# A change to a kernel

A Trainium2 kernel in Tile. Each change is traced through the code before it is run; then its result is given, and at the end why.

## The inputs

From the reference program:

~~~python
D_MODEL = 1024
BATCH = 1
SEQ = 256
DEPTH = 2
CHUNK = 64
Q_BLOCK = 128
N_EVEN = (DEPTH + 1) // 2
N_ODD = DEPTH // 2
DN_ALPHA = (2.0 * DEPTH) ** 0.25
DN_BETA = (8.0 * DEPTH) ** -0.25
LN_EPS = 1e-5
RMS_EPS = 1e-6
GLA_HEADS = 4
GLA_DK = 64
GLA_DV = 128
GLA_GATE_RANK = 16
GLA_TAU = 16.0
GLA_QK = GLA_HEADS * GLA_DK
GLA_V = GLA_HEADS * GLA_DV
GLA_SPLITS = (GLA_QK, GLA_QK, GLA_V, GLA_V, GLA_GATE_RANK)
GLA_IN = sum(GLA_SPLITS)
GLA_OFFSETS = tuple(int(o) for o in np.cumsum(GLA_SPLITS)[:-1])
RW_HEADS = 8
RW_N = 64
RW_W = RW_HEADS * RW_N
RW_DECAY_RANK = 64
RW_A_RANK = 64
RW_GATE_RANK = 160
RW_GN_EPS = 64e-5
RW_SPLITS = (RW_W, RW_W, RW_W, RW_DECAY_RANK, RW_A_RANK, RW_GATE_RANK)
RW_IN = sum(RW_SPLITS)
RW_OFFSETS = tuple(int(o) for o in np.cumsum(RW_SPLITS)[:-1])
EVEN_IN = GLA_IN + RW_IN
EVEN_MIX = GLA_V + RW_W
MLA_HEADS = 16
MLA_NOPE = 64
MLA_ROPE = 32
MLA_V = 64
MLA_Q_RANK = 768
MLA_KV_RANK = 256
MLA_MIX = MLA_HEADS * MLA_V
HEAD_DIM = 64
def setup_inputs(seed=0):
    out = dict(first_inputs(seed))
    for name, value in second_inputs(seed + 1).items():
        if name != "x":
            out[name + "_2"] = value
    return out
def setup_inputs(seed=0):
    import zlib
    import numpy as np
    out = dict(_drawn_inputs(seed))
    spreads = {}
    factors = {'gla_gate_w2': 3.734,
     'gla_gate_b': 8.0,
     'gla_norm_g': 8.0,
     'rwkv_w2': 3.457,
     'rwkv_a0': 7.562,
     'rwkv_k_k': 8.0,
     'rwkv_k_a': 8.0,
     'rwkv_r_k': 3.765,
     'rwkv_ln_g': 8.0,
     'rwkv_ln_b': 8.0,
     'mla_q_norm_g': 8.0,
     'mla_kv_norm_g': 8.0,
     'e_norm_2': 8.0,
     'e_qk_norm_2': 8.0,
     'e_sinks_2': 14.626,
     'e_mem_norm_2': 8.0,
     'o_norm_2': 7.483,
     'o_qk_norm_2': 8.0,
     'o_mem_norm_2': 8.0}
    for name, (base, spread) in spreads.items():
        noise = np.random.default_rng([zlib.crc32(name.encode()), seed]).standard_normal(out[name].shape)
        drawn = base * np.exp(spread * noise) if base else spread * noise
        out[name] = __import__('jax').numpy.asarray(drawn.astype(out[name].dtype))
    for name, factor in factors.items():
        out[name] = (out[name] * factor).astype(out[name].dtype)
    return out
~~~

## The kernel

This version passes the check below. Parts that the changes do not touch are left out, as marked.

~~~python
import heapq
import math
from contextlib import ExitStack
import numpy as np
import concourse.bass as bass
import concourse.tile as tile
from concourse import mybir
from concourse._compat import with_exitstack
F32 = mybir.dt.float32
F32R = mybir.dt.float32r
BF16 = mybir.dt.bfloat16
I32 = mybir.dt.int32
U16 = mybir.dt.uint16
AF = mybir.ActivationFunctionType
OP = mybir.AluOpType
AX = mybir.AxisListType.X
P = 128
D = 1024
S = 256
FH = 2816
ALPHA = math.sqrt(2.0)
# ... lines 22 to 25 left out
DECAY = math.exp(-0.5)
SLOPES = [2.0 ** (-8.0 * h / 12.0) for h in range(1, 13)]
INV_FREQ = [1.0, 0.5623413324356079, 0.3162277638912201, 0.17782793939113617, 0.10000000149011612, 0.05623413249850273,
# ... lines 29 to 33 left out
MARK = 0
WARMUP = 10
STEAL = {}
HOLD = 100.0
ASIDE = ()
HASTE = (0.0, 50.0)
FAST = (1, 1, 1)
AHEAD_OF = {"rk": -300.0, "rr": -100.0, "rv": 0.0}
GLUE = True
# ... lines 43 to 49 stand in the diff
WINDOW, RAISE, LOWER = 3413.0, 0.76, 0.40
KEEP, SPAN = 0.455, 1403.0
FILL = 0.776
TURN = 92.0
SLOTS = {"t2": (2048, 35), "t1": (1024, 12), "t05": (512, 8), "ts": (128, 22), "raw": (8192, 2),
         "w": (4096, 24), "ps": (2048, 8)}
class VT:
    def __init__(self, tag, group, words, dt, size, n):
        self.tag, self.group, self.words, self.dt, self.size, self.n = tag, group, words, dt, size, n
# ... lines 59 to 62 left out
class A:
# ... lines 64 to 72 left out
    def rearrange(self, pat, **kw):
        lhs, rhs = (_groups(x) for x in pat.split("->"))
        dims = []
        for g_, n in zip(lhs, self.sh.shape):
            known = [kw.get(x) for x in g_]
            if len(g_) == 1:
                known = [n]
            elif None in known:
                q = 1
                for x in known:
                    q *= x or 1
                known[known.index(None)] = n // q
            dims += known
        names = [x for g_ in lhs for x in g_]
        size = dict(zip(names, dims))
        assert names == [x for g_ in rhs for x in g_]
        out = []
        for g_ in rhs:
            q = 1
            for x in g_:
                q *= size[x]
            out.append(q)
        sh = self.sh.reshape(out)
        assert np.shares_memory(sh, self.sh)
        return self._v(sh, "rearrange", (pat,), kw)
# ... lines 98 to 103 left out
    def dt(self):
        for name, args, _ in reversed(self.path):
# ... lines 106 to 128 left out
def _groups(t):
    out, cur = [], None
    for w in t.replace("(", " ( ").replace(")", " ) ").split():
# ... lines 132 to 136 left out
        elif cur is not None:
# ... lines 138 to 149 left out
        self.plan, self.name = plan, name
# ... lines 151 to 156 left out
class Plan:
    def __init__(self):
        self.ops, self.tiles = [], []
        self.group = "m"
# ... lines 161 to 163 left out
    def tile(self, tag, words, dt, group=None):
        size = 2 if dt == BF16 else 4
        if (words, size) not in _base:
            _base[words, size] = np.empty((P, words), {2: np.int16, 4: np.int32}[size])
        vt = VT(tag, group or self.group, words, dt, size, len(self.tiles))
        self.tiles.append(vt)
        return A(vt, _base[words, size], ())
# ... lines 171 to 220 left out
    def schedule(self):
# ... lines 222 to 230 left out
        for tag, (_, n) in SLOTS.items():
# ... lines 232 to 321 left out
        while len(out) < n:
# ... lines 323 to 325 left out
            for e in ENG:
                while free_at[e] <= now and (avail[e] or e in STEAL):
# ... lines 328 to 401 left out
                    for vt in op.new:
                        for w in wait.pop((vt.tag, vt.group), []):
# ... lines 404 to 428 left out
        scale, bias = kw.get("scale"), kw.get("bias")
# ... lines 430 to 514 left out
def chunk(name, i, rows, segs, first=()):
    K, c = rows // P, sum(n for _, n in segs)
# ... lines 517 to 534 left out
def row_blocks(name, i, rows):
    K = rows // P
# ... lines 537 to 542 left out
WTS = dict(
    lr=chunk("even_w_in", 0, D, [(3088, 288), (1536, 16)], (1, 2)),
    rk=chunk("even_w_in", 0, D, [(2064, 512)]),
# ... lines 546 to 573 left out
for _name, _, _n in VECS:
# ... lines 575 to 606 left out
class Unit:
# ... lines 608 to 610 left out
    def ready(self, eng=None, fast=False):
# ... lines 612 to 614 left out
        src = self.load()
# ... lines 616 to 643 left out
        self.c, self.K, pieces = spec
# ... lines 645 to 657 left out
class G:
    def __init__(self, tc):
        self.tc, self.plan, self.nc_ = tc, Plan(), 0
        self.V, self.SC, self.PE, self.GP, self.SP = (Eng(self.plan, n) for n in ("vector", "scalar", "tensor", "gpsimd", "sync"))
    def C(self, shape, dt=F32):
        self.nc_ += 1
        n = 1
        for x in shape[1:]:
            n *= x
        return self.shaped(self.plan.tile(f"c{self.nc_}", n, dt), shape)
    def T(self, shape, dt=F32):
        e = 2 if dt == BF16 else 4
        n = 1
        for x in shape[1:]:
            n *= x
        tag = min((SLOTS[t][0], t) for t in ("ts", "t05", "t1", "t2") if SLOTS[t][0] >= n * e)[1]
        return self.shaped(self.plan.tile(tag, SLOTS[tag][0] // e, dt)[:, :n], shape)
    def T2(self, dt=F32, group=None):
        return f3(self.plan.tile("w", 1024, dt, group), 512)
# ... lines 677 to 682 left out
    def mm(self):
        return self.plan.tile("ps", 512, F32, self.plan.group + "mm")
    def ax(self):
        return self.plan.tile("ps", 512, F32)
    def emit(self, ctx):
# ... lines 688 to 694 left out
        for op in order:
            for vt in op.new:
                tag = vt.tag if vt.slot is None else f"{vt.tag}_{vt.slot}"
                vt.tile = (pp if vt.tag == "ps" else sb).tile([P, vt.words], vt.dt, tag=tag, name=f"v{vt.n}")
            r = getattr(getattr(nc, op.eng), op.meth)(*[real(x) for x in op.args], **{k: real(x) for k, x in op.kw.items()})
            if EMITTED is not None:
                EMITTED[r.ins.name] = op
EMITTED = None
def f3(ap, b):
    return ap.rearrange("p (a b) -> p a b", b=b)
def bc(ap, n):
    return ap.unsqueeze(2).broadcast_to([ap.shape[0], ap.shape[1], n])
# ... lines 707 to 709 left out
def kernel_body(ctx: ExitStack, tc: tile.TileContext, x, xturn, pos, cols, lowr, wall, mem, memturn, ln_g, ln_b,
# ... lines 711 to 713 left out
    V, SC, PE, GP, SP = g.V, g.SC, g.PE, g.GP, g.SP
    T, C, plan = g.T, g.C, g.plan
# ... lines 716 to 718 left out
    def mm3(o, a, b, first, last):
        PE.matmul(o, a[0], b[0], start=first, stop=False)
        PE.matmul(o, a[0], b[1], start=False, stop=False)
        PE.matmul(o, a[1], b[0], start=False, stop=last)
    def mm1(o, a, b, first=True, last=True):
        PE.matmul(o, a, b, start=first, stop=last)
    one = T([P, P])
    V.memset(one, 1.0)
    ps = g.ax()
    for _ in range(WARMUP):
        mm1(ps[:, 0:P], one, one)
    iq = T([P, P], I32)
    GP.iota(iq, pattern=[[1, P]], base=0, channel_multiplier=0)
    ip = T([P, P], I32)
    GP.iota(ip, pattern=[[0, P]], base=0, channel_multiplier=1)
    ident = C([P, P])
    V.tensor_tensor(ident, ip, iq, op=OP.is_equal)
    xs_ = [g.T2(F32R, "X") for _ in range(4)]
    xh, xl = [f3(a[:, 0], S) for a in xs_], [f3(a[:, 1], S) for a in xs_]
    chlr = Chunk(g, WTS["lr"], True)
    def turned(src, i, fine=False):
        t_ = T([P, 2, S])
        if fine:
            for j in range(2):
                SP.dma_start(t_[:, j], src[i, :, j])
                if j == 0:
                    chlr.units[0].load()
        else:
            SP.dma_start(t_, src[i])
        return t_
# ... lines 749 to 753 left out
    for i in range(4):
        for j in (slice(0, 1), slice(1, 2)) if i == 0 else (slice(0, 2),):
# ... lines 756 to 763 left out
    def x0t(k, t):
        a, b = x0(k)
        return a[:, t * P:(t + 1) * P], b[:, t * P:(t + 1) * P]
    cols_ = C([P, NCOL])
    SP.dma_start(cols_, cols)
    chrk = Chunk(g, WTS["rk"], True)
    for u in chrk.units[0:2]:
        u.load()
    posi = C([P, 2], I32)
# ... lines 773 to 815 stand in the diff
    V.tensor_tensor(xr, ip, iq, op=OP.bitwise_xor)
    ip64 = T([P, 64], I32)
    V.tensor_scalar(ip64, ip[:, 0:64], 63, None, op0=OP.bitwise_and)
    iq64 = iq[:, 0:64]
    m64 = T([P, 2, 64], BF16)
    V.tensor_tensor(m64[:, 0], iq64, ip64, op=OP.is_gt)
    V.tensor_tensor(m64[:, 1], iq64, ip64, op=OP.is_ge)
    own32 = T([P, 2, 32], BF16)
    xr64 = T([P, 64], I32)
    V.tensor_tensor(xr64, ip64, iq64, op=OP.bitwise_xor)
    V.tensor_scalar(own32.rearrange("p a b -> p (a b)"), xr64, 32.0, None, op0=OP.is_lt)
    ip32, xr32, sh32 = (T([P, 32], I32) for _ in range(3))
    iq32 = iq[:, 0:32]
    V.tensor_scalar(ip32, ip[:, 0:32], 31, None, op0=OP.bitwise_and)
    V.tensor_tensor(xr32, ip32, iq32, op=OP.bitwise_xor)
    id32, lo32, gt32 = (T([P, 32], BF16) for _ in range(3))
    V.tensor_tensor(gt32, iq32, ip32, op=OP.is_gt)
    V.tensor_tensor(id32, ip32, iq32, op=OP.is_equal)
    V.tensor_tensor(lo32, iq32, ip32, op=OP.is_lt)
    up32, lev32 = T([P, 5, 32], BF16), T([P, 5, 32], BF16)
    for s in range(5):
        V.tensor_scalar(sh32, xr32, s, None, op0=OP.logical_shift_right)
# ... lines 838 to 856 stand in the diff
    def form_a(outs, ch, eng=None, fast=False):
        for u in ch.units:
            u.ready(eng, fast)
            for k in u.ks:
                wh, wl = u.w(k)
                xhk, xlk = x0(k)
                for o, c0, m in outs:
                    PE.matmul(o, wh[:, c0:c0 + m], xhk, start=k == 0, stop=False)
                    PE.matmul(o, wh[:, c0:c0 + m], xlk, start=False, stop=False)
# ... lines 866 to 876 stand in the diff
    SPLIT = {"rk": (None, FAST[0]), "rr": (GP if FAST[1] > 1 else None, FAST[1]), "rv": (GP if FAST[2] > 1 else None, FAST[2])}
    pss = [g.mm() for _ in range(3)]
    form_a([(pss[0][:, 0:S], 0, P), (pss[1][:, 0:S], P, P), (pss[2][0:48, 0:S], 256, 48)], chlr)
    lr = shifted(pss[0:2], P, 12)
    gl2 = shifted(pss[2:3], 32, 14)
    glr = T([48, S])
    SC.activation(glr[32:48], pss[2][32:48, 0:S], AF.Copy)
    tw = T([64, S])
    SC.activation(tw, lr[0:64, 0], AF.Tanh)
# ... lines 886 to 889 left out
    V.tensor_scalar(sg1, sg1, 0.5, 0.5, op0=OP.mult, op1=OP.add)
    V.tensor_scalar(sg2, sg2, 0.5, 0.5, op0=OP.mult, op1=OP.add)
    half = C([P, 8])
    V.tensor_scalar(half, cl("w0", 0, 8), 0.5, None, op0=OP.mult)
    omka = C([P, 4])
    V.tensor_scalar(omka, cl("ka", 0, 4), -1.0, 1.0, op0=OP.mult, op1=OP.add)
    e0, e1, e2, av, bcs, bs = [], [], [], [], [], []
    for j in range(2):
        ps = g.ax()
        for d_ in range(2):
            mm1(ps[:, d_ * S:(d_ + 1) * S], w2a2[0:64, (2 * j + d_) * P:(2 * j + d_ + 1) * P], tw)
        th = T([P, 512])
        for d_ in range(2):
            SC.activation(th[:, d_ * S:(d_ + 1) * S], ps[:, d_ * S:(d_ + 1) * S], AF.Tanh, bias=half[:, 2 * j + d_:2 * j + d_ + 1], scale=0.5)
        ld = T([P, 512])
        SC.activation(ld, th, AF.Copy, scale=-0.5 * DECAY, bias=-0.5 * DECAY)
        b_ = T([P, 512])
        V.tensor_tensor_scan(b_, scan64, ld, 0.0, op0=OP.mult, op1=OP.add)
# ... lines 908 to 911 left out
        e0.append(T([P, 512])); e1.append(T([P, 512])); e2.append(T([P, 512]))
        SC.activation(e1[j], bcn, AF.Exp)
        SC.activation(e0[j], bex, AF.Exp)
        SC.activation(e2[j], bcn, AF.Exp, scale=-1.0)
        bcs.append(bcn)
        bs.append(b_)
        ps = g.ax()
        for d_ in range(2):
            mm1(ps[:, d_ * S:(d_ + 1) * S], w2a2[64:128, (2 * j + d_) * P:(2 * j + d_ + 1) * P], al)
        a_ = T([P, 512])
        for d_ in range(2):
            SC.activation(a_[:, d_ * S:(d_ + 1) * S], ps[:, d_ * S:(d_ + 1) * S], AF.Tanh, bias=half[:, 4 + 2 * j + d_:5 + 2 * j + d_], scale=0.5)
        SC.activation(a_, a_, AF.Copy, scale=0.5, bias=0.5)
        av.append(a_)
    esc = []
    for j in range(2):
        e_ = T([P, 2, 3])
        b4 = bs[j].rearrange("p (d c s) -> p d c s", d=2, c=4)
        c4 = bcs[j].rearrange("p (d c s) -> p d c s", d=2, c=4)
        V.tensor_add(e_, c4[:, :, 0:3, 63], b4[:, :, 1:4, 31])
        SC.activation(e_, e_, AF.Exp)
        esc.append(e_)
    def proj_a(name, mu):
        ch = chrk if name == "rk" else Chunk(g, WTS[name])
        pss = [g.mm() for _ in range(4)]
        form_a([(pss[i][:, 0:S], i * P, P) for i in range(4)], ch, *SPLIT[name])
        plan.prio = AHEAD_OF[name]
        return [shifted(pss[2 * j:2 * j + 2], P, mu + 2 * j) for j in range(2)]
    plan.group = "k"
    kf = proj_a("rk", 4)
    kk0 = []
    psn = g.ax()
    for j in range(2):
        q_, sq = T([P, 2, S]), T([P, 2, S])
# ... lines 946 to 965 stand in the diff
    ar, bk = [], []
    plan.prio = 0.0
# ... lines 968 to 998 stand in the diff
    plan.group = "m"
# ... lines 1000 to 1006 stand in the diff
        for d_ in range(2):
            o = psg[:, d_ * S:(d_ + 1) * S]
            mm1(o, g2t[:, (2 * j + d_) * P:(2 * j + d_ + 1) * P], sg1, True, False)
            mm1(o, g2u[0:32, (2 * j + d_) * P:(2 * j + d_ + 1) * P], sg2, False, True)
        q12 = g.T2()
        q1, q2 = f3(q12[:, 0], S), f3(q12[:, 1], S)
        for d_ in range(2):
            SC.activation(q1[:, d_], psg[:, d_ * S:(d_ + 1) * S], AF.Identity, scale=cl("lng", 2 * j + d_))
            V.scalar_tensor_tensor(q2[:, d_], bv[:, d_], cl("lnb", 2 * j + d_), psg[:, d_ * S:(d_ + 1) * S], op0=OP.add, op1=OP.mult)
        gg1.append(q1)
        gg2.append(q2)
    vu = []
    for cc in range(2):
        ps = g.ax()
        p4 = ps.rearrange("p (a h b) -> p a h b", a=4, h=2)
        for hp in range(4):
            PE.transpose(ps[:, hp * P:(hp + 1) * P], vf[hp // 2][:, hp % 2, cc * P:(cc + 1) * P], ident)
        w_ = g.plan.tile("w", 1024, F32)
        vu.append([w_[:, 512 * c:512 * c + 512].rearrange("p (h a b) -> p h a b", h=2, a=4) for c in range(2)])
        for c in range(2):
# ... lines 1027 to 1037 stand in the diff
    def rw_gram(c):
        m_ = []
        for h in range(2):
# ... lines 1041 to 1047 stand in the diff
        for h in range(2):
            for j in range(2):
                r_ = QS[h][j]
                GP.tensor_mul(tt[r_, 1], m_[h][r_, :, 0, 32 * j:32 * j + 32], bmid(up32[r_, 0], 4))
        GP.tensor_add(tt[:, 1], tt[:, 1], bmid(id32, 4))
        flip(tt[:, 0], tt[:, 1])
        btk = None
        if c < 3:
            btk = T([P, 2, 4, 64])
# ... lines 1057 to 1063 stand in the diff
        V.transpose(dst.rearrange("p a b -> p (a b)"), src.rearrange("p a b -> p (a b)"))
    def quarters():
        return [(hp, h, j) for hp in range(4) for h in range(2) for j in range(2)]
    def rw_level(q, s):
        tt = q["tt"]
        w_ = g.ax()[:, 0:P].rearrange("p (a b) -> p a b", b=32)
        for hp, h, j in quarters():
            r_ = QS[h][j]
            mm1(w_[r_, hp], q["m"][h][r_, hp, 0, 32 * j:32 * j + 32], tt[r_, 0, hp])
        wm = T([P, 4, 32])
        V.tensor_mul(wm, w_, bmid(lev32[:, s], 4))
        d_ = g.ax()[:, 0:P].rearrange("p (a b) -> p a b", b=32)
        for hp, h, j in quarters():
            r_ = QS[h][j]
            mm1(d_[r_, hp], wm[r_, hp], tt[r_, 1, hp])
# ... lines 1079 to 1082 left out
    def rw_last(q):
        tt = q["tt"]
        nn = T([P, 4, 2, 32])
        for hp in range(4):
            GP.tensor_mul(nn[:, hp], bmid(tt[:, 1, hp], 2), own32)
        w_ = g.ax()[:, 0:P].rearrange("p (a b) -> p a b", b=32)
        d_ = g.ax()[:, 0:P].rearrange("p (a b) -> p a b", b=32)
        for hp in range(4):
            for h in range(2):
                mm1(w_[QS[h][1], hp], q["m"][h][QS[h][0], hp, 0, 32:64], tt[QS[h][0], 0, hp])
        wm = T([P, 4, 32])
        for h in range(2):
            V.tensor_copy(wm[QS[h][1]], w_[QS[h][1]])
        for hp in range(4):
            for h in range(2):
                mm1(d_[QS[h][0], hp], wm[QS[h][1], hp], tt[QS[h][1], 1, hp])
# ... lines 1099 to 1101 left out
    def rw_step(q, c, z, yn):
        v_ = vu[c // 2][c % 2]
        p0 = g.ax()
        r0 = sl4(p0)
        for hp in range(4):
            for h in range(2):
                mm1(r0[XS[h], hp], q["m"][h][HS[h], hp, 0], v_[HS[h], h, hp], True, c == 0)
            if c:
                for h in range(2):
                    mm1(r0[XS[h], hp], blk(ar, 0, hp, c, HS[h]), z[HS[h], hp], False, True)
        r0s = T([P, 4, 64])
        SC.activation(r0s, r0, AF.Copy)
        p1 = g.ax()
        u_ = sl4(p1)
        for hp, h in PAIRS:
            mm1(u_[XS[h], hp], q["tt"][XS[h], hp], r0s[XS[h], hp])
# ... lines 1118 to 1120 left out
        if c < 3:
            pz = g.ax()
            z_ = sl4(pz)
            for hp, h in PAIRS:
                mm1(z_[HS[h], hp], q["btk"][:, h, hp], v_[:, h, hp])
            zn = T([P, 4, 64])
            src = z_
            if c:
                V.tensor_add(zn, z_, z)
                src = zn
            for j in range(2):
                V.tensor_mul(zn[:, 2 * j:2 * j + 2], src[:, 2 * j:2 * j + 2], bc(esc[j][:, :, c], 64))
        py = g.ax()
        y_ = sl4(py)
        for hp in range(4):
            for h in range(2):
                mm1(y_[HS[h], hp], q["m"][h][:, hp, 1], v_[:, h, hp], True, c == 0)
            if c:
                for h in range(2):
                    mm1(y_[HS[h], hp], blk(ar, 1, hp, c, HS[h]), z[HS[h], hp], False, True)
        st, mv = T([P, 4, 6]), T([P, 4, 2])
        for hp in range(4):
# ... lines 1143 to 1147 left out
        V.tensor_sub(yd, y_, bc(mv[:, :, 0], 64))
        for h in range(2):
            V.tensor_mul(yn[HS[c % 2], :, h], yd[HS[h]], bc(rs[HS[h]], 64))
        return zn
    oT = [[None, None] for _ in range(2)]
    def rwkv():
        z = None
        for c in range(4):
            plan.group = f"R{c}"
# ... lines 1157 to 1163 left out
            if c % 2:
                t = c // 2
                y4 = f3(g.ax(), P)
                for hp in range(4):
                    PE.transpose(y4[:, hp], yn[:, hp].rearrange("p a b -> p (a b)"), ident)
# ... lines 1169 to 1180 left out
    plan.group = "B"
# ... lines 1182 to 1184 left out
    def gla():
        qk = []
        plan.group = "Q"
        pss = [g.mm() for _ in range(4)]
        form_a([(pss[i][:, 0:S], i * P, P) for i in range(4)], chg)
        for j in range(2):
            t_ = T([P, 512])
# ... lines 1192 to 1194 left out
        plan.group = "B"
        ps = g.ax()
        for d_ in range(2):
            mm1(ps[:, d_ * S:(d_ + 1) * S], gw2[:, d_ * P:(d_ + 1) * P], glr[32:48])
        az, mn = T([P, 512]), T([P, 512])
        for d_ in range(2):
            s_ = slice(d_ * S, (d_ + 1) * S)
            SC.activation(az[:, s_], ps[:, s_], AF.Abs, bias=cl("gb", d_))
            V.tensor_scalar(mn[:, s_], ps[:, s_], cl("gb", d_), 0.0, op0=OP.add, op1=OP.min)
        SC.activation(az, az, AF.Exp, scale=-1.0)
        SC.activation(az, az, AF.Ln, bias=1.0)
# ... lines 1206 to 1208 left out
        V.tensor_tensor_scan(b_, scan128, la, 0.0, op0=OP.mult, op1=OP.add)
# ... lines 1210 to 1213 left out
        def blocks(qq, kk_, fn):
            pss = [quarter(g.ax()), quarter(g.ax())]
            for up in range(2):
                for t in range(2):
                    for hp in range(2):
                        for d_ in range(4):
                            us, c_ = HS[up], hp * S + t * P + 32 * d_
# ... lines 1221 to 1225 left out
        for s in range(7):
# ... lines 1227 to 1237 left out
            if s == 5:
# ... lines 1239 to 1241 left out
                for t in range(2):
                    for hp in range(2):
                        for d_ in range(2):
                            for up in range(2):
                                us, c_ = HS[up], hp * S + t * P + 64 * d_
                                mm1(pss[up][64 * d_:64 * d_ + 32, 2 * t + hp], ks[us, c_:c_ + 32], qs[us, c_ + 32:c_ + 64])
                for up in range(2):
                    for d_ in range(2):
                        r_ = slice(64 * d_, 64 * d_ + 32)
# ... lines 1251 to 1253 left out
            for t in range(2):
                for hp in range(2):
                    for up in range(2):
                        c_ = hp * S + t * P
# ... lines 1258 to 1261 left out
        for up in range(2):
            for d_ in range(4):
                r_ = slice(32 * d_, 32 * d_ + 32)
# ... lines 1265 to 1269 left out
        SC.activation(kx, kx, AF.Exp, scale=-1.0 / 16)
# ... lines 1271 to 1273 left out
        pss = [g.ax(), g.ax()]
        for hp in range(2):
# ... lines 1276 to 1279 left out
        plan.group = "C"
# ... lines 1281 to 1298 left out
        plan.group = "B"
        hg = C([P, 1])
        V.tensor_scalar(hg, cl("gn"), 0.5, None, op0=OP.mult)
        for t in range(2):
# ... lines 1303 to 1313 left out
            for hd in range(4):
                s_ = slice(hd * P, (hd + 1) * P)
                V.scalar_tensor_tensor(og[:, s_], po[:, s_], rs[:, hd:hd + 1], sg[t][:, s_], op0=OP.mult, op1=OP.mult)
            pt = g.ax()
            for hd in range(4):
                s_ = slice(hd * P, (hd + 1) * P)
# ... lines 1320 to 1336 left out
    V.tensor_tensor(up128, iq, ip, op=OP.is_ge)
# ... lines 1338 to 1342 left out
    V.tensor_tensor(df, ip, iq, op=OP.subtract)
# ... lines 1344 to 1348 left out
    for d_ in (dwin, dall):
# ... lines 1350 to 1359 left out
    s_ = T([P, 2, 12])
# ... lines 1361 to 1380 left out
    def halves_t(xs, gname=None):
        ts = []
        plan.prio = -HASTE[1]
# ... lines 1384 to 1386 left out
        plan.prio = 0.0
        return parts(ts)
    def sumsq(xs, scale=None):
# ... lines 1390 to 1400 left out
        SC.activation(sq, f3(ps, 64), AF.Square, scale=rst)
        ss = T([P, n])
        V.tensor_reduce(ss, sq, axis=AX, op=OP.add)
        rs = T([P, n])
        rstd_of(rs, ss, 1.0 / 64, EPS)
        V.tensor_scalar(rs, rs, rst, None, op0=OP.mult)
        V.tensor_mul(dst, f3(ps, 64), bc(rs, 64))
    def hat_t(hat, n, w, scale):
        ts = []
# ... lines 1410 to 1418 left out
    def pairs_t(hat, n, scale, hi, lo=None):
        h2 = hat.rearrange("p a b -> p (a b)")
        for p0 in range(0, n // 2, 4):
# ... lines 1422 to 1426 left out
            h_ = hi[:, p0:p0 + m]
# ... lines 1428 to 1430 left out
    def dots(t, jobs, q, k, stop=True):
        for a, b in ((0, 0),) if t == 0 else ((0, 0), (0, 1), (1, 0)):
            for o, h, kp in jobs:
                hs = HS[h % 2]
                q_, k_ = (q, k) if t == 0 else (q[a], k[b])
# ... lines 1436 to 1461 left out
    def attend(nh, scores, vals, uns, sm, sink=None, rows=False):
        nb = len(vals)
# ... lines 1464 to 1466 left out
        if rows:
            rounds = [[slice(h0 + u, min(h0 + 2 * hb, nh), 2) for u in range(2)] for h0 in range(0, nh, 2 * hb)]
        else:
            rounds = [[slice(h0, min(h0 + hb, nh))] for h0 in range(0, nh, hb)]
        def points(sls):
            pss = [g.ax() for _ in sls]
            jobs = [[(h, ps[:, i * nk:(i + 1) * nk]) for i, h in enumerate(range(nh)[sl])] for sl, ps in zip(sls, pss)]
# ... lines 1474 to 1476 left out
        def weights(sl, ps):
# ... lines 1478 to 1482 left out
            if sink is not None:
                V.scalar_tensor_tensor(nm, sink[:, sl], -1.0, nm, op0=OP.mult, op1=OP.min)
            pr = T([P, n, nk])
            if sm is None:
                su = T([P, n])
                for i, h in enumerate(heads):
                    SC.activation(pr[:, i], p3[:, i], AF.Exp, bias=nm[:, i:i + 1], accum_out=su[:, i:i + 1])
                V.reciprocal(su, su)
                for i in range(n):
                    GP.tensor_scalar(pr[:, i], pr[:, i], su[:, i:i + 1], 1.0, op0=OP.mult, op1=OP.mult)
                return pr
            for i, h in enumerate(heads):
                SC.activation(pr[:, i], p3[:, i], AF.Exp, bias=nm[:, i:i + 1], accum_out=sm[:, h:h + 1])
            if sink is not None:
# ... lines 1497 to 1500 left out
            return pr
        pts = {}
        def turn(sl, pr, on_scalar):
            heads = range(nh)[sl]
            n = len(heads)
            pt = g.ax()
            for i in range(n):
                for j in range(nb):
                    o = (i * nb + j) * P
                    PE.transpose(pt[:, o:o + P], pr[:, i, j * P:(j + 1) * P], ident)
            pT = T([P, n, nk])
            if on_scalar:
                SC.activation(pT, f3(pt[:, 0:n * nk], nk), AF.Copy)
            else:
                V.tensor_copy(pT, f3(pt[:, 0:n * nk], nk))
            for i, h in enumerate(heads):
                pts[h] = pT[:, i]
        def values(first, last):
            for h0 in range(first, last, 2):
                for j, v in enumerate(vals):
                    for u in range(2):
                        mm1(pv[64 * u:64 * u + 64, h0 // 2], v(h0 + u), pts[h0 + u][:, j * P:(j + 1) * P], j == 0, j == nb - 1)
            if last == nh:
                o = 0
                for un in uns:
                    ul = None
                    if sm is None:
# ... lines 1528 to 1530 left out
                    if ul is not None:
                        V.tensor_sub(ul, pv[:, o:o + m], un.bitcast(F32))
                    o += m
        todo = later.setdefault(plan.group, [])
        k = 0
        for r in rounds:
            pss = points(r)
            for i, sl in enumerate(r):
                pr = weights(sl, pss[i])
                last = i == len(r) - 1
                def step(sl=sl, pr=pr, k=k, last=last, r=r):
                    turn(sl, pr, k % 2)
# ... lines 1543 to 1549 left out
    def weighted_t(w, un):
        pt = g.ax()
        for i in range(4):
            PE.transpose(pt[:, i * P:(i + 1) * P], w[:, i * P:(i + 1) * P], ident)
# ... lines 1554 to 1560 left out
    def memory():
        rst = []
        for t in range(2):
            mt = [T([P, 512]) for _ in range(2)]
            for h in range(2):
                SP.dma_start(mt[h], mem[0, t * P:(t + 1) * P, h * 512:(h + 1) * 512])
            rs = C([P, 1])
            rstd_of(rs, sumsq(mt), 1.0 / D, EPS)
            rst.append(rs)
        for name, gname, w, kc in (("e", "emem", "me", COL["eqk"] + 5), ("o", "omem", "mo", COL["oqk"] + 3)):
            ch = Chunk(g, WTS[w])
            mv = T([P, 2, 256])
            mk = [T([P, 2, 2, P], F32R) for _ in range(2)]
            pss = [g.mm(), g.mm()]
            for i, u in enumerate(ch.units):
# ... lines 1576 to 1578 left out
                for j in range(2):
                    gc = cl(gname, 2 * i + j)
                    SC.activation(oh[:, j], raw[:, j], AF.Identity, scale=gc)
                    V.scalar_tensor_tensor(ol[:, j], raw[:, j], gc, oh[:, j].bitcast(F32), op0=OP.mult, op1=OP.subtract)
                for t in range(2):
                    s_ = slice(t * P, (t + 1) * P)
                    for j in range(2):
                        mm3(pss[t], (oh[:, j, s_], ol[:, j, s_]), u.w(2 * i + j), i == j == 0, i == 3 and j == 1)
            for t in range(2):
                SC.activation(mv[:, t], pss[t][:, 256:512], AF.Identity, scale=rst[t])
                hat = T([P, 4, 64])
# ... lines 1590 to 1595 stand in the diff
        a, b = T([P, n, 16, 2]), T([P, n, 16, 2])
        a3, b3 = a.rearrange("p n i j -> p n (i j)"), b.rearrange("p n i j -> p n (i j)")
        V.tensor_mul(a3, src, bmid(cs[t][:, 0], n))
        V.tensor_mul(b3, src, bmid(cs[t][:, 1], n))
        d4 = dst.rearrange("p n (i j) -> p n i j", j=2)
        V.tensor_add(d4[:, :, :, 0], a[:, :, :, 0], b[:, :, :, 1])
        V.tensor_add(d4[:, :, :, 1], a[:, :, :, 1], b[:, :, :, 0])
    lngb = {}
    def ln_tiles(i, j, mark):
        if (i, j) not in lngb:
            r = []
            for src in (ln_g, ln_b):
                t_ = g.T2(group="ln")
                for h in range(2):
                    GP.dma_start(t_[:, h], src[i, j, h * 512:(h + 1) * 512].partition_broadcast(P)).wait_for(mark)
                    r.append(t_[:, h])
# ... lines 1612 to 1619 left out
    def colproj(xT, chs, evac, first=0, slow=None):
        for ci, ch in enumerate(chs, first):
            ps = g.mm()
            for i, u in enumerate(ch.units):
                u.ready(GP if (slow, ci, i) in ASIDE else None)
                for k in u.ks:
                    mm3(ps[:, 0:ch.c], xT(k), u.w(k), k == 0, k == ch.K - 1)
                yield
            evac(ci, ps)
    def rowproj(aT, units, pss, after=None):
        n = len(units)
        for k, u in enumerate(units):
            u.ready()
            wh, wl = u.w(k)
            for h in range(2):
                s_ = slice(512 * h, 512 * h + 512)
                o = len(plan.ops)
                mm3(pss[h], aT(k), (wh[:, s_], wl[:, s_]), k == 0, k == n - 1)
# ... lines 1638 to 1640 left out
    def layernorm(pss, xs, gb):
        plan.prio = -HASTE[0]
        st, mv = T([P, 2, 6]), T([P, 2])
        rs = [T([P, 512]) for _ in range(2)]
        for h in range(2):
            V.scalar_tensor_tensor(rs[h], xs[h], ALPHA, pss[h], op0=OP.mult, op1=OP.add)
# ... lines 1647 to 1650 left out
        for h in range(2):
            V.scalar_tensor_tensor(rs[h], rs[h], mv[:, 0:1], gb[h], op0=OP.subtract, op1=OP.mult)
        for h in range(2):
            V.scalar_tensor_tensor(rs[h], rs[h], rd, gb[2 + h], op0=OP.mult, op1=OP.add)
        plan.prio = 0.0
        return rs
    def pairs(t, xs, both):
        if not both:
            both += [(f3(g.plan.tile("w", 1024, F32R, "x"), S), f3(g.plan.tile("w", 1024, F32R, "x"), S)) for _ in range(2)]
        s_ = slice(t * P, (t + 1) * P)
        plan.prio = -HASTE[1]
        for h in range(2):
            split_t(lambda i: xs[h][:, i * P:(i + 1) * P], dst=[both[h][u][:, :, s_] for u in range(2)])
        plan.prio = 0.0
        return parts(both)
    def ffn(t, xs, i):
# ... lines 1667 to 1671 left out
        s_ = slice(t * P, (t + 1) * P)
        own = fs.setdefault(t, [])
        def evac(ci, ps):
            tg, u1 = T([P, 256]), T([P, 256])
            SC.activation(tg, ps[:, 0:256], AF.Tanh, scale=0.5)
            V.scalar_tensor_tensor(u1, tg, 1.0, ps[:, 0:256], op0=OP.add, op1=OP.mult)
# ... lines 1678 to 1682 left out
        yield from colproj(lambda k: tuple(a[:, s_] for a in x2(k)), mine, evac, slow=i)
# ... lines 1684 to 1687 left out
        else:
            hs = fs["h"] = []
            for ch in gu[n_own:]:
                ch.ready()
                oh, ol = T([P, 2, S], F32R), T([P, 2, S], F32R)
                for i in range(2):
# ... lines 1694 to 1700 left out
                    V.scalar_tensor_tensor(u1, u1, 1.0, ps[:, 0], op0=OP.add, op1=OP.mult)
# ... lines 1702 to 1704 left out
                hs.append((oh, ol))
                yield
            fs["n"] = 3
            for _ in range(LAG):
                yield
        def hT(k):
            if k < 2 * n_own:
                return tuple(a[:, k % 4] for a in own[k // 4])
            return tuple(a[:, k % 2, s_] for a in fs["h"][k // 2 - n_own])
        pss = [g.mm(), g.mm()]
# ... lines 1715 to 1718 left out
    def mla(t, xT):
        st = {}
        khat = T([P, 32])
        def evac_in(ci, ps):
            if ci == 0:
# ... lines 1724 to 1726 left out
                c_ = T([P, 256])
# ... lines 1728 to 1730 left out
            else:
                c_ = T([P, 384])
# ... lines 1733 to 1735 left out
                if ci == 2:
# ... lines 1737 to 1739 left out
                    ts = []
# ... lines 1741 to 1776 left out
        pss = [g.mm(), g.mm()]
        yield from rowproj(parts(yts), wts["o1"], pss, plan.ops[st["mark"]] if MARK else None)
        return pss
    def gated(t, xs, gname, chs, evac_qkv, nq, wo, leave=None):
# ... lines 1781 to 1783 left out
        GP.tensor_scalar(hr, rs, 0.5, None, op0=OP.mult)
# ... lines 1785 to 1810 left out
        for _ in wo:
# ... lines 1812 to 1815 left out
        for h, a, n in ((0, 0, 512), (1, 0, 256), (1, 256, 256)):
            c_ = slice(512 * h + a, 512 * h + a + n)
# ... lines 1818 to 1830 left out
    def biased(q, k, slopes, dist, t, kp=lambda h: h // 2):
# ... lines 1832 to 1866 left out
    def odd(t, xs):
# ... lines 1868 to 1872 left out
        def attend_c(h0, n, un, sm):
            def scores(jobs):
                k = st["k", (h0 + jobs[0][0]) // 4]
                dots(t, [(o, h, (h0 + h) % 4 // 2) for h, o in jobs], st["q", h0], k, False)
                for h, o in jobs:
                    hs = HS[h % 2]
# ... lines 1879 to 1883 left out
        def evac(ci, ps, rs, un, sm):
            if ci == 0:
# ... lines 1886 to 1901 left out
                n_ = T([P, 2, 64], F32R)
# ... lines 1903 to 1936 left out
        plan.group = str(t)
        pss = [g.mm(), g.mm()]
# ... lines 1939 to 1945 left out
        pss = yield from ffn(t, xs, 0)
# ... lines 1947 to 1951 left out
        pss = yield from mla(t, halves_t(xs))
# ... lines 1953 to 1956 left out
        pss = yield from ffn(t, xs, 1)
# ... lines 1958 to 1996 left out
~~~

## The check

Each version is built for the chip and then run in the instruction-level simulator with its race detector on. The run must end, and the outputs must be finite and agree with the reference within bounds. A version can fail by a data race, a semaphore race, a deadlock, NaN or inf, wrong values, a read of memory that it has not written, or a refusal by the build. The simulator fills memory that was never written with NaN and refuses most reads of bytes that still belong to an earlier tile. Tile gives a tile its slot at its first write; tiles of one tag take their slots in the order in which the code first writes them, while other ready work may be reordered; a deadlock over slots is found when the kernel is built. The race detector takes semaphore waits and drains, with what follows from them, as order. Queue order serves between TensorE's matmuls and transposes, except in the row-tile case below; on another engine it does not order a compute instruction's write after an earlier compute instruction's read, whatever the distance. It also counts as data races, when nothing orders them, two engines on one PSUM bank and 32-partition quadrant, reads included; two matmuls from different row tiles of one tiling mode into one bank and quadrant; and two Pool instructions in which different Q7 cores both read or both write the same 16 partitions, the cores being counted from each operand's start partition. A wait on an engine's compute instruction covers its earlier compute instructions. Most reads of SBUF or PSUM bytes last written under another tensor's name are refused, padding included.

## Change 1, to the kernel above

~~~diff
--- before.py
+++ after.py
@@ -43,7 +43,7 @@
 AHEAD = 1
 ACROSS = True
 SHARE = 2
-SIDE = (0.437, 0.619)
+SIDE = (-0.05, 0.2)
 ORDER = {"t2": [("k", 11), ("v", 3), ("m", 13), ("Q", 2), ("R0", 8), ("B", 0), ("C", 0), ("R2", 3), ("R3", 0), ("R1", 3), ("M", 10), ("0", 3)], "w": [("X", 4), ("m", 8), ("x", 4, "m")], "ps": [("m", 1), ("mmm", 3), ("kmm", 4), ("Qmm", 2), ("k", 1), ("vmm", 3), ("R0", 1), ("R1", 1), ("R2", 0), ("B", 1), ("R3", 1), ("Bmm", 0), ("Cmm", 0), ("M", 1), ("Mmm", 3)]}
 CAP = {("ps", "mmm"): 8, ("ps", "R0"): 1, ("ps", "R1"): 3, ("ps", "R2"): 3, ("ps", "R3"): 2, ("ps", "Bmm"): 3, ("ps", "B"): 3, ("ps", "Cmm"): 2, ("ps", "Mmm"): 2, ("ps", "M"): 1}
 TABLES = {AF.Exp: 0, AF.Tanh: 0, AF.Ln: 5, AF.Sin: 9}
@@ -773,43 +773,19 @@
     SP.dma_start(posi, pos)
     posf = C([P, 2])
     V.tensor_copy(posf, posi)
-    invf = C([P, 16])
-    for i, f in enumerate(INV_FREQ):
-        GP.memset(invf[:, i:i + 1], f)
-    cs = []
-    TWO_PI = 2.0 * math.pi
-    C1 = 6.28125
-    C2 = float(int((TWO_PI - C1) * 2 ** 22)) / 2 ** 22
-    C3 = TWO_PI - C1 - C2
-    MAGIC = 12582912.0
-    for t in range(2):
-        ang, n_ = T([P, 16]), T([P, 16])
-        r_ = T([P, 2, 16])
-        V.tensor_scalar(ang, invf, posf[:, t:t + 1], None, op0=OP.mult)
-        V.tensor_scalar(n_, ang, 1.0 / TWO_PI, MAGIC, op0=OP.mult, op1=OP.add)
-        V.tensor_scalar(n_, n_, MAGIC, None, op0=OP.subtract)
-        s_ = r_[:, 1]
-        V.scalar_tensor_tensor(s_, n_, -C1, ang, op0=OP.mult, op1=OP.add)
-        V.scalar_tensor_tensor(s_, n_, -C2, s_, op0=OP.mult, op1=OP.add)
-        V.scalar_tensor_tensor(s_, n_, -C3, s_, op0=OP.mult, op1=OP.add)
-        c_ = r_[:, 0]
-        V.tensor_scalar(c_, s_, math.pi / 2, None, op0=OP.add)
-        V.tensor_scalar(n_, c_, math.pi, -TWO_PI, op0=OP.is_gt, op1=OP.mult)
-        V.tensor_add(c_, c_, n_)
-        V.tensor_scalar(r_, r_, 3.1415925, -3.1415925, op0=OP.min, op1=OP.max)
-        sc_ = T([P, 2, 16])
-        SC.activation(sc_, r_, AF.Sin)
-        w_ = C([P, 2, 32])
-        V.tensor_copy(f3(w_[:, 0], 2), bc(sc_[:, 0], 2))
-        V.tensor_copy(f3(w_[:, 1], 2)[:, :, 0], sc_[:, 1])
-        V.tensor_scalar(f3(w_[:, 1], 2)[:, :, 1], sc_[:, 1], -1.0, None, op0=OP.mult)
-        cs.append(w_)
     w2a2, g2t, g2u = (T([P, 512]) for _ in range(3))
     for i, t_ in enumerate((w2a2, g2t, g2u)):
         SP.dma_start(t_[0:(P, P, 48)[i]], lowr[i, 0:(P, P, 48)[i]])
     gw2 = g2u[32:48, 0:256]
     def cl(name, i=0, n=1, p=P):
         return cols_[0:p, COL[name] + i:COL[name] + i + n]
+    scan64 = T([P, 512])
+    GP.memset(scan64, 1.0)
+    GP.memset(f3(scan64, 64)[:, :, 0:1], 0.0)
+    scan128 = T([P, 512])
+    GP.memset(scan128, 1.0)
+    GP.memset(f3(scan128, 128)[:, :, 0:1], 0.0)
+    plan.group = "K"
     gt = C([P, P])
     V.tensor_tensor(gt, iq, ip, op=OP.is_gt)
     xr = T([P, P], I32)
@@ -838,19 +814,14 @@
         V.scalar_tensor_tensor(up32[:, s], sh32, 1.0, gt32, op0=OP.is_equal, op1=OP.mult)
         if s:
             V.scalar_tensor_tensor(lev32[:, s], sh32, 1.0, lo32, op0=OP.is_equal, op1=OP.mult)
-    scan64 = T([P, 512])
-    GP.memset(scan64, 1.0)
-    GP.memset(f3(scan64, 64)[:, :, 0:1], 0.0)
-    scan128 = T([P, 512])
-    GP.memset(scan128, 1.0)
-    GP.memset(f3(scan128, 128)[:, :, 0:1], 0.0)
     bones = T([P, P])
     V.tensor_scalar(bones, xr, 64.0, None, op0=OP.is_lt)
     ind2 = C([P, 2])
     V.tensor_copy(ind2, f3(bones, 64)[:, :, 0])
+    plan.group = "m"
     def rstd_of(dst, src, mul, eps):
         tmp = T(list(dst.shape))
-        GP.tensor_scalar(tmp, src, mul, eps, op0=OP.mult, op1=OP.add)
+        V.tensor_scalar(tmp, src, mul, eps, op0=OP.mult, op1=OP.add)
         GP.tensor_tensor(dst, tmp, mhalf[0:dst.shape[0], 0:dst.shape[1]], op=OP.pow)
     mhalf = C([P, 32])
     GP.memset(mhalf, -0.5)
@@ -866,11 +837,10 @@
                     PE.matmul(o, wl[:, c0:c0 + m], xhk, start=False, stop=k == 7)
     def shifted(pss, m, mu):
         nb = len(pss)
-        d, r_ = T([m, nb, S]), T([m, nb, S])
+        d = T([m, nb, S])
         for j in range(nb):
             SC.activation(d[:, j], pss[j][0:m, 0:S], AF.Identity, scale=omu[0:m, mu + j:mu + j + 1])
-            SC.activation(r_[:, j], pss[j][0:m, 0:S], AF.Identity, scale=cl("mu", mu + j, p=m))
-        GP.tensor_add(d[:, :, 1:S], d[:, :, 1:S], r_[:, :, 0:S - 1])
+            V.scalar_tensor_tensor(d[:, j, 1:S], pss[j][0:m, 0:S - 1], cl("mu", mu + j, p=m), d[:, j, 1:S], op0=OP.mult, op1=OP.add)
         return d
     omu = C([P, 15])
     V.tensor_scalar(omu, cl("mu", 0, 15), -1.0, 1.0, op0=OP.mult, op1=OP.add)
@@ -946,20 +916,20 @@
         for d_ in range(2):
             SC.activation(sq[:, d_], kf[j][:, d_], AF.Square, scale=cl("kk", 2 * j + d_))
         for d_ in range(2):
-            GP.tensor_scalar(q_[:, d_], kf[j][:, d_], cl("kk", 2 * j + d_), 1.0, op0=OP.mult, op1=OP.mult)
-        for d_ in range(2):
-            for t in range(2):
+            SC.activation(q_[:, d_], kf[j][:, d_], AF.Identity, scale=cl("kk", 2 * j + d_))
+        for t in range(2):
+            for d_ in range(2):
                 o = t * 8 + 2 * (2 * j + d_)
                 mm1(psn[:, o:o + 2], sq[:, d_, t * P:(t + 1) * P], ind2)
         kk0.append(q_)
     nrm = T([P, 16])
     V.tensor_scalar(nrm, psn[:, 0:16], 1e-24, None, op0=OP.max)
-    rn = T([P, 16])
-    GP.tensor_tensor(rn, nrm, mhalf[:, 0:16], op=OP.pow)
     rnb = []
     for t in range(2):
+        rn = T([P, 8])
+        GP.tensor_tensor(rn, nrm[:, 8 * t:8 * t + 8], mhalf[:, 0:8], op=OP.pow)
         r_ = T([P, 8, 64])
-        V.tensor_copy(r_, bc(rn[:, 8 * t:8 * t + 8], 64))
+        V.tensor_copy(r_, bc(rn, 64))
         rnb.append(r_.rearrange("p a b -> p (a b)"))
     plan.prio, plan.group = 0.0, "m"
     rf = proj_a("rr", 0)
@@ -968,31 +938,37 @@
     HS = (slice(0, 64), slice(64, 128))
     XS = (HS[1], HS[0])
     QS = [[slice(x.start + 32 * j, x.start + 32 * j + 32) for j in range(2)] for x in XS]
-    prs = []
+    kp0, prs = [], [T([P, 2, S]) for _ in range(2)]
     for j in range(2):
-        ps = g.ax()
-        for d_ in range(2):
-            for t in range(2):
-                PE.transpose(ps[:, d_ * S + t * P:d_ * S + (t + 1) * P], rnb[t][:, (2 * j + d_) * P:(2 * j + d_ + 1) * P], ident)
-        kkn = T([P, 512])
-        V.tensor_mul(kkn, kk0[j].rearrange("p a b -> p (a b)"), ps)
-        ar.append(g.T2())
-        bk.append(g.plan.tile("w", 1024, F32).rearrange("p (c i a) -> p c i a", i=2, a=64))
-        V.scalar_tensor_tensor(ar[j][:, 0], kkn, -1.0, e0[j], op0=OP.mult, op1=OP.mult)
-        V.tensor_mul(kkn, kkn, av[j])
-        for h in range(2):
-            V.tensor_mul(bk[j][HS[h], :, 1 - h], f3(kkn, 64)[HS[h]], f3(e2[j], 64)[HS[h]])
         kp = T([P, 2, S])
         for d_ in range(2):
             SC.activation(kp[:, d_], av[j][:, d_ * S:(d_ + 1) * S], AF.Identity, scale=cl("ka", 2 * j + d_), bias=omka[:, 2 * j + d_:2 * j + d_ + 1])
-        V.tensor_mul(kp, kp, kf[j])
-        for h in range(2):
-            V.tensor_mul(bk[j][HS[h], :, h], kp.rearrange("p a (c b) -> p (a c) b", b=64)[HS[h]], f3(e2[j], 64)[HS[h]])
-        V.tensor_mul(ar[j][:, 1], rf[j].rearrange("p a b -> p (a b)"), e1[j])
-        pr = T([P, 2, S])
-        for d_ in range(2):
-            V.scalar_tensor_tensor(pr[:, d_], rf[j][:, d_], cl("rk", 2 * j + d_), kp[:, d_], op0=OP.mult, op1=OP.mult)
-        prs.append(pr)
+        kp0.append(kp)
+    for t in range(2):
+        s_ = slice(t * P, (t + 1) * P)
+        ps = f3(g.ax(), P)
+        for i in range(4):
+            PE.transpose(ps[:, i], rnb[t][:, i * P:(i + 1) * P], ident)
+        ar.append(g.plan.tile("w", 1024, F32).rearrange("p (i a b) -> p i a b", i=2, a=4))
+        bk.append(g.plan.tile("w", 1024, F32).rearrange("p (h c i a) -> p h c i a", h=4, c=2, i=2))
+        for j in range(2):
+            h_ = slice(2 * j, 2 * j + 2)
+            turn = lambda a: f3(a, S)[:, :, s_]
+            c4 = lambda a: a.rearrange("p h (c a) -> p h c a", c=2)
+            kkn = T([P, 2, P])
+            V.tensor_mul(kkn, kk0[j][:, :, s_], ps[:, h_])
+            V.scalar_tensor_tensor(ar[t][:, 0, h_], kkn, -1.0, turn(e0[j]), op0=OP.mult, op1=OP.mult)
+            V.tensor_mul(kkn, kkn, turn(av[j]))
+            kp = T([P, 2, P])
+            V.tensor_mul(kp, kp0[j][:, :, s_], kf[j][:, :, s_])
+            for h in range(2):
+                V.tensor_mul(bk[t][HS[h], h_, :, 1 - h], c4(kkn)[HS[h]], c4(turn(e2[j]))[HS[h]])
+                V.tensor_mul(bk[t][HS[h], h_, :, h], c4(kp)[HS[h]], c4(turn(e2[j]))[HS[h]])
+            V.tensor_mul(ar[t][:, 1, h_], rf[j][:, :, s_], turn(e1[j]))
+            V.tensor_mul(prs[j][:, :, s_], rf[j][:, :, s_], kp)
+    brk = T([P, 4, P])
+    for i in range(4):
+        SC.activation(brk[:, i], bones, AF.Identity, scale=cl("rk", i))
     plan.group = "v"
     vf = proj_a("rv", 8)
     plan.prio = 0.0
@@ -1000,7 +976,8 @@
     gg1, gg2 = [], []
     for j in range(2):
         psb = g.ax()
-        mm1(psb, bones, prs[j].rearrange("p a b -> p (a b)"))
+        for d_ in range(2):
+            mm1(psb[:, d_ * S:(d_ + 1) * S], brk[:, 2 * j + d_], prs[j][:, d_])
         bv = T([P, 2, S])
         V.tensor_mul(bv, f3(psb, S), vf[j])
         psg = g.ax()
@@ -1027,11 +1004,9 @@
             for h in range(2):
                 SC.activation(vu[cc][c][HS[h], h], p4[HS[c], :, h], AF.Copy)
     def blk(ts, i, hp, c, hs):
-        o = (hp % 2) * S + c * 64
-        return ts[hp // 2][hs, i, o:o + 64]
-    def kb(hp, c, hs, i=None):
-        t_ = bk[hp // 2][hs, (hp % 2) * 4 + c]
-        return t_.rearrange("p i a -> p (i a)") if i is None else t_[:, i]
+        return ts[c // 2][hs, i, hp, 64 * (c % 2):64 * (c % 2) + 64]
+    def kb(hp, c, h):
+        return bk[c // 2][HS[h], hp, c % 2].rearrange("p i a -> p (i a)")
     PAIRS = [(hp, h) for hp in range(4) for h in range(2)]
     def sl4(ps, o=0):
         return ps[:, o:o + 256].rearrange("p (a b) -> p a b", b=64)
@@ -1041,7 +1016,7 @@
             pa = g.ax()
             p4 = pa.rearrange("p (a b c) -> p a b c", a=4, b=2)
             for hp in range(4):
-                mm1(p4[:, hp], kb(hp, c, HS[h]), blk(ar, slice(0, 2), hp, c, HS[h]))
+                mm1(p4[:, hp], kb(hp, c, h), blk(ar, slice(0, 2), hp, c, HS[h]))
             m_.append(T([P, 4, 2, 64]))
             V.tensor_mul(m_[h], p4, m64.unsqueeze(1).broadcast_to([P, 4, 2, 64]))
         tt = T([P, 2, 4, 32])
@@ -1057,7 +1032,7 @@
             for h in range(2):
                 t_ = sl4(g.ax())
                 for hp in range(4):
-                    PE.transpose(t_[:, hp], kb(hp, c, HS[h]), ident[HS[h], HS[h]])
+                    PE.transpose(t_[:, hp], kb(hp, c, h), ident[HS[h], HS[h]])
                 SC.activation(btk[:, h], t_, AF.Copy)
         return dict(m=m_, tt=tt, btk=btk)
     def flip(dst, src):
@@ -1590,6 +1565,39 @@
                 head_rms(pss[t][:, 0:256], 4, rst[t], hat)
                 pairs_t(hat, 4, cols_[:, kc:kc + 1], *[a[:, :, t] for a in mk])
             mem_kv[name] = mk, [(lambda h, t=t, mv=mv: mv[:, t, h * 64:(h + 1) * 64]) for t in range(2)]
+    plan.group = "P"
+    invf = C([P, 16])
+    for i, f in enumerate(INV_FREQ):
+        GP.memset(invf[:, i:i + 1], f)
+    TWO_PI = 2.0 * math.pi
+    C1 = 6.28125
+    C2 = float(int((TWO_PI - C1) * 2 ** 22)) / 2 ** 22
+    C3 = TWO_PI - C1 - C2
+    MAGIC = 12582912.0
+    ang, n_ = T([P, 2, 16]), T([P, 2, 16])
+    r_ = T([P, 2, 2, 16])
+    for t in range(2):
+        V.tensor_scalar(ang[:, t], invf, posf[:, t:t + 1], None, op0=OP.mult)
+    V.tensor_scalar(n_, ang, 1.0 / TWO_PI, MAGIC, op0=OP.mult, op1=OP.add)
+    V.tensor_scalar(n_, n_, MAGIC, None, op0=OP.subtract)
+    s_ = r_[:, 1]
+    V.scalar_tensor_tensor(s_, n_, -C1, ang, op0=OP.mult, op1=OP.add)
+    V.scalar_tensor_tensor(s_, n_, -C2, s_, op0=OP.mult, op1=OP.add)
+    V.scalar_tensor_tensor(s_, n_, -C3, s_, op0=OP.mult, op1=OP.add)
+    c_ = r_[:, 0]
+    V.tensor_scalar(c_, s_, math.pi / 2, None, op0=OP.add)
+    V.tensor_scalar(n_, c_, math.pi, -TWO_PI, op0=OP.is_gt, op1=OP.mult)
+    V.tensor_add(c_, c_, n_)
+    V.tensor_scalar(r_, r_, 3.1415925, -3.1415925, op0=OP.min, op1=OP.max)
+    sc_ = T([P, 2, 2, 16])
+    SC.activation(sc_, r_, AF.Sin)
+    cs = []
+    for t in range(2):
+        w_ = C([P, 2, 32])
+        V.tensor_copy(f3(w_[:, 0], 2), bc(sc_[:, 0, t], 2))
+        V.tensor_copy(f3(w_[:, 1], 2)[:, :, 0], sc_[:, 1, t])
+        V.tensor_scalar(f3(w_[:, 1], 2)[:, :, 1], sc_[:, 1, t], -1.0, None, op0=OP.mult)
+        cs.append(w_)
     plan.group = "M"
     memory()
     def rope(dst, src, n, t):
~~~

### Trace

1. The diff in order, no judgement yet.
 - `SIDE` goes from (0.437, 0.619) to (-0.05, 0.2); it is a scheduling constant.
 - The rotary tables (`invf`, `ang`, `n_`, `r_`, `sc_`, `cs`) leave the head and reappear before `plan.group = "M"`, in group "P", with both t in one tile.
 - `scan64` and `scan128` move up. The mask block goes into group "K".
 - `rstd_of`: its first op moves from Pool to Vector.
 - `shifted`: `r_` is dropped and one Vector op reads PSUM.
 - `kk0`: `q_` moves from Pool to Scalar. `rn` becomes [P, 8] per t.
 - `ar`, `bk`, `prs`: split by token half t instead of channel half j. `cl("rk")` moves into `brk`.
 - `psb`: two matmuls replace one. `blk` and `kb` get new indices, and their callers follow.

2. `shifted`. Scalar writes `d[:, j]` = omu·x over S columns; then `V.scalar_tensor_tensor(d[:, j, 1:S], pss[j][0:m, 0:S - 1], cl("mu", ...), d[:, j, 1:S])` adds mu·x(t-1). Column 0 keeps omu·x(0), which equals the old result. Are the operands legal? There is one PSUM input and one SBUF input; the Trainium skill allows a VectorE instruction at most one tensor input from PSUM. Output and in1 cover the same bytes at the same step, so no element is read after a neighbour's write. For `gl2`, m=32 and nb=1; Scalar separately reads partitions 32:48 of that bank, but Tile tracks the bank and orders two engines on it.

3. `rstd_of`. `src` was readable by Pool, hence SBUF; Vector reads it too. `tmp` then crosses from Vector to Pool, an ordinary tracked tile dependence.

4. Norm of kk. `psn` columns are o = t·8 + 2·(2j+d_). For t=0, j=0, d_=0 that is 0:2; for t=1, j=1, d_=1 it is 14:16. All 16 are written, each by a complete start/stop matmul. `first_mm` clears bits and not data, so earlier columns survive. `rn` for t reads `nrm[:, 8t:8t+8]`, and `mhalf[:, 0:8]` lies inside [P, 32], which a memset fills. `bc(rn, 64)` gives [P, 8, 64], the shape of `r_`.

5. New layouts. `ar[t]` has 1024 words as (i=2, a=4, b=128). `bk[t]` has 4·2·2·64 = 1024. `A.rearrange` fills the one unknown as 1024//8 = 128 and 1024//16 = 64. `c4(turn(e2[j]))` takes [P, 2, 128] with strides (256, 1) and splits it into (2, 2, 64) with strides (256, 64, 1): a numpy view, so `assert np.shares_memory` holds. The engine pattern has at most three free dims, which fits the three 3-D patterns that the Trainium skill gives for this instruction form.

6. Do indices match? Transpose i of `rnb[t]` yields channels of head pair hp=i by 128 tokens. `ps[:, h_]` for j=1 is i=2,3; `kk0[1][:, :, s_]` has d_=0,1, which is hp 2 and 3. Lambda `turn` reads `s_` at call time, inside the same t trip, and nothing printed rebinds it in between. Vector's SBUF pairs all start at partition 0, or both at `HS[h].start`, so quadrants agree.

7. Readers. Trip c=0: `blk` gives `ar[0][hs, i, hp, 0:64]`. Trip c=1: columns 64:128. Trip c=3: `ar[1]`, columns 64:128, tokens 192..255. `kb(hp, 3, h)` is `bk[1][HS[h], hp, 1]`, contiguous in (i, a). Is every byte written? For h=0, i=1 gets kkn·e2 and i=0 gets kp·e2; for h=1 they swap; j covers hp 0..3 and t both halves. The assignment of i to h equals the old one, so the masks and `m_` quarters keep their meaning. The transposes in `btk` use `ident[HS[h], HS[h]]` on 64 partitions as before.

8. Bonus term. Before: bonesᵀ·(rk·rf·kp). Now `brk[:, i]` scales the rows of `bones` by rk(i), and the row is the contraction partition, so the product is the same. `prs[j]` is written for both token halves before `prs[j][:, d_]` is read. The two matmuls start separate, complete groups at columns 0:256 and 256:512 of one bank; the second clears bits only. kp is (av·ka + omka)·kf, as before.

9. Rotary block. `ang`, `n_` are [P, 2, 16], 128 bytes, tag "ts". `r_`, `sc_` are 256 bytes, tag "t05". `s_ = r_[:, 1]` and `c_ = r_[:, 0]` are both written in full before the clamp on all of `r_`. `cs[t]` takes `sc_[:, 0, t]` (cos) and `sc_[:, 1, t]` (sin), and the sign goes to the same places. Its printed reader is `rope`; the function is defined after the block, so its calls come later and `cs` exists. `posf` is still made at the head. Rebinding `n_`, `r_`, `s_`, `c_` and `c4` harms no printed closure.

10. Space and slots. Constants: `invf` and two `w_` merely move, so the C total is unchanged. Group m's "w" tiles stay ar 2, bk 2, q12 2, vu 2 = 8. In "t2", `kp0` 2, `prs` 2 and `brk` 1 are new or longer lived, while `kkn` and the per-half `kp` drop to "t1". A rough peak is e0..e2 6, av 2, kf 2, kk0 2, rnb 2, rf 2, kp0 2, prs 2, g2t/g2u/scan128 3, about 23 of 35. In "t05" the long-lived tiles are `iq`, `ip`, `m64`, `up32`, `lev32`, and `bones` until `brk` reads it, with `xr` passing through, against 8 slots.

11. Could groups "K" and "P", absent from `ORDER`, or the negative `SIDE`, stall or break the planner? `schedule` is left out. The printed code already uses "w" tiles in group "ln", and "t2" tiles may be drawn in group "1", neither listed in `ORDER`; an unlisted group is thus an existing case. `emit` gives each slot its own Tile tag and issues in the planned order. How `SIDE` is used is not printed, so this remains a residual risk, not a finding.

12. Weighing. Values, write coverage and operand rules close in steps 2 to 9. The riskiest new access is the read of `bk`/`ar` by token half; it closes with `return bk[c // 2][HS[h], hp, c % 2]...` matched to the writes over t, j and h. What remains is a planner stall over slots through unprinted lines. The forecast is a pass.

Verdict before the run: it passes the check (chance of passing: 80 in 100).

### Result

The version passed the check. It also gave the right result on a Trainium2 chip.

## Why change 1 passed

A near version was refused by the build:

~~~text
AssertionError: matmul: the stationary operand (lhsT) lowers to [[1024, 64], [-64, 2], [1, 64]], which must be a [K, M] pattern with exactly one free dimension (got 3 dims including the partition dim); slice or rearrange lhsT so its free dims merge (the compiler back end: "RHS AP can only have one free dimension")
  line 2002, in kernel: kernel_body(tc, *args, o)
  line 1990, in kernel_body: g.emit(ctx)
  line 699, in emit: r = getattr(getattr(nc, op.eng), op.meth)(*[real(x) for x in op.args], **{k: real(x) for k, x in op.kw.items()})
~~~

From that version to this one:

~~~diff
--- before.py
+++ after.py
@@ -44,5 +44,5 @@
 ACROSS = True
 SHARE = 2
-SIDE = (0.437, 0.619)
+SIDE = (-0.05, 0.2)
 ORDER = {"t2": [("k", 11), ("v", 3), ("m", 13), ("Q", 2), ("R0", 8), ("B", 0), ("C", 0), ("R2", 3), ("R3", 0), ("R1", 3), ("M", 10), ("0", 3)], "w": [("X", 4), ("m", 8), ("x", 4, "m")], "ps": [("m", 1), ("mmm", 3), ("kmm", 4), ("Qmm", 2), ("k", 1), ("vmm", 3), ("R0", 1), ("R1", 1), ("R2", 0), ("B", 1), ("R3", 1), ("Bmm", 0), ("Cmm", 0), ("M", 1), ("Mmm", 3)]}
 CAP = {("ps", "mmm"): 8, ("ps", "R0"): 1, ("ps", "R1"): 3, ("ps", "R2"): 3, ("ps", "R3"): 2, ("ps", "Bmm"): 3, ("ps", "B"): 3, ("ps", "Cmm"): 2, ("ps", "Mmm"): 2, ("ps", "M"): 1}
@@ -962,6 +962,7 @@
             kp = T([P, 2, P])
             V.tensor_mul(kp, kp0[j][:, :, s_], kf[j][:, :, s_])
-            V.tensor_mul(bk[t][:, h_, :, 1], c4(kkn), c4(turn(e2[j])))
-            V.tensor_mul(bk[t][:, h_, :, 0], c4(kp), c4(turn(e2[j])))
+            for h in range(2):
+                V.tensor_mul(bk[t][HS[h], h_, :, 1 - h], c4(kkn)[HS[h]], c4(turn(e2[j]))[HS[h]])
+                V.tensor_mul(bk[t][HS[h], h_, :, h], c4(kp)[HS[h]], c4(turn(e2[j]))[HS[h]])
             V.tensor_mul(ar[t][:, 1, h_], rf[j][:, :, s_], turn(e1[j]))
             V.tensor_mul(prs[j][:, :, s_], rf[j][:, :, s_], kp)
@@ -1006,6 +1007,5 @@
         return ts[c // 2][hs, i, hp, 64 * (c % 2):64 * (c % 2) + 64]
     def kb(hp, c, h):
-        t_ = bk[c // 2][HS[h], hp, c % 2]
-        return t_[:, ::-1] if h else t_
+        return bk[c // 2][HS[h], hp, c % 2].rearrange("p i a -> p (i a)")
     PAIRS = [(hp, h) for hp in range(4) for h in range(2)]
     def sl4(ps, o=0):
~~~

The place most open to breaking is the stationary operand of the gram product, `mm1(p4[:, hp], kb(hp, c, h), blk(ar, slice(0, 2), hp, c, HS[h]))`. The upper channel half needs its two 64-column blocks in the opposite order to the lower half.

The near version stored both halves alike, `bk[t][:, h_, :, 1]` and `bk[t][:, h_, :, 0]`, and reversed on the read with `t_[:, ::-1] if h else t_`. For h=1 that gives the message's `[[1024, 64], [-64, 2], [1, 64]]`: 64 partitions with a 1024-element row step, two blocks stepped by -64, and 64 contiguous elements. Two free dimensions cannot merge. The rule comes from the message: lhsT must be a [K, M] pattern with exactly one free dimension.

The passing version puts the swap in the writes, `bk[t][HS[h], h_, :, 1 - h]` for kkn and `bk[t][HS[h], h_, :, h]` for kp. Index i steps 64 over 64 contiguous words, so `rearrange("p i a -> p (i a)")` merges to one run of 128 for either h. The old kernel also stored the swap and read with the same rearrange. `SIDE` differs too, but the message concerns only the operand pattern.

The trace in hindsight. The deciding step is 7: it finds `kb` "contiguous in (i, a)" and the blocks swapped by h in the writes. It uses this for values and coverage; it does not state the one-free-dimension rule for lhsT, which the near version's message supplies. Step 1 is wrong about `prs`, which stays one tile per j and is only filled by token half, as step 8 says; Recounted: 1024//8 = 128 and 1024//16 = 64 in step 5; 16 norm columns in step 4; 128 and 256 bytes in step 9; 8 "w" tiles and about 23 "t2" tiles in step 10. Steps 10 and 11 rested partly on the left-out `schedule`; the pass settles the slot and `SIDE` doubts for this version, and the chip's right result agrees.

To carry over. When a change re-lays out a matmul's stationary operand, write out the lowered [step, count] list for each branch of the read, and check that the free dims merge into one; a reversed block order stored in the writes merges here, one taken by a negative-step view does not.
